# A change to a kernel

A Trainium2 kernel in Tile. Each change is traced through the code before it is run; then its result is given, and at the end why.

## The inputs

From the reference program:

~~~python
D_MODEL = 1024
BATCH = 1
SEQ = 1024
DEPTH = 2
HEAD_DIM = 64
N_A_LAYERS = DEPTH // 2
N_B_LAYERS = DEPTH - N_A_LAYERS
MEM_LEN = 256
MEM_HEADS = 4
MEM_W = MEM_HEADS * HEAD_DIM
CONV_W = D_MODEL - MEM_W
CONV_K = 31
NSA_HEADS = (D_MODEL - MEM_W) // HEAD_DIM
NSA_W = NSA_HEADS * HEAD_DIM
NSA_KV_GROUPS = 2
HEADS_PER_GROUP = NSA_HEADS // NSA_KV_GROUPS
CMP_L = 32
CMP_STRIDE = 16
CMP_HID = 256
SEL_L = 64
N_SEL = 16
WIN = 512
Q_BLOCK = 128
D_FF = 4 * D_MODEL
KV_W = 6 * NSA_KV_GROUPS * HEAD_DIM
A_IN_W = 2 * CONV_W + MEM_W
B_IN_W = NSA_W + MEM_W + 3 * NSA_HEADS
kernel_name = 'yoco_conformer_nsa_hybrid'
_drawn_inputs = setup_inputs
def setup_inputs(seed: int = 0) -> dict:
    key = jax.random.key(seed)
    ks = iter(jax.random.split(key, 32))
    def w(shape, fan_in):
        return jax.random.normal(next(ks), shape, jnp.float32) * fan_in ** -0.5
    def gain(shape):
        return 1.0 + 0.1 * jax.random.normal(next(ks), shape, jnp.float32)
    def bias(shape):
        return 0.01 * jax.random.normal(next(ks), shape, jnp.float32)
    return {
        'x': jax.random.normal(next(ks), (BATCH, SEQ, D_MODEL), jnp.float32),
        'mem': jax.random.normal(next(ks), (BATCH, MEM_LEN, D_MODEL), jnp.float32),
        'norm_mix_g': gain((DEPTH, D_MODEL)),
        'norm_mlp_g': gain((DEPTH, D_MODEL)),
        'mem_norm_g': gain((D_MODEL,)),
        'w_mem_kv': w((DEPTH, D_MODEL, 2 * MEM_W), D_MODEL),
        'mem_q_norm_g': gain((DEPTH, HEAD_DIM)),
        'mem_k_norm_g': gain((DEPTH, HEAD_DIM)),
        'w_out': w((DEPTH, D_MODEL, D_MODEL), D_MODEL),
        'w_mlp_in': w((DEPTH, D_MODEL, D_FF), D_MODEL),
        'w_mlp_out': w((DEPTH, D_FF, D_MODEL), D_FF),
        'a_w_in': w((N_A_LAYERS, D_MODEL, A_IN_W), D_MODEL),
        'a_b_glu': bias((N_A_LAYERS, 2 * CONV_W)),
        'a_dw': w((N_A_LAYERS, CONV_K, CONV_W), CONV_K),
        'a_dw_b': bias((N_A_LAYERS, CONV_W)),
        'a_ln_g': gain((N_A_LAYERS, CONV_W)),
        'a_ln_b': bias((N_A_LAYERS, CONV_W)),
        'b_w_in': w((N_B_LAYERS, D_MODEL, B_IN_W), D_MODEL),
        'b_gate_b': bias((N_B_LAYERS, 3 * NSA_HEADS)),
        'b_q_norm_g': gain((N_B_LAYERS, HEAD_DIM)),
        'kv_norm_g': gain((D_MODEL,)),
        'w_kv': w((D_MODEL, KV_W), D_MODEL),
        'k_norm_g': gain((3, HEAD_DIM)),
        'cmp_pe_k': 0.1 * jax.random.normal(next(ks), (CMP_L, HEAD_DIM), jnp.float32),
        'cmp_pe_v': 0.1 * jax.random.normal(next(ks), (CMP_L, HEAD_DIM), jnp.float32),
        'cmp_w1_k': w((CMP_L * HEAD_DIM, CMP_HID), CMP_L * HEAD_DIM),
        'cmp_w2_k': w((CMP_HID, HEAD_DIM), CMP_HID),
        'cmp_w1_v': w((CMP_L * HEAD_DIM, CMP_HID), CMP_L * HEAD_DIM),
        'cmp_w2_v': w((CMP_HID, HEAD_DIM), CMP_HID),
    }
def setup_inputs(seed=0):
    import zlib
    import numpy as np
    out = dict(_drawn_inputs(seed))
    spreads = {}
    factors = {'mem_norm_g': 6.467,
     'mem_q_norm_g': 8.0,
     'mem_k_norm_g': 8.0,
     'a_b_glu': 8.0,
     'a_dw_b': 5.399,
     'a_ln_b': 8.0,
     'b_gate_b': 28.633,
     'b_q_norm_g': 8.0,
     'kv_norm_g': 3.464,
     'k_norm_g': 8.0,
     'cmp_pe_k': 8.0,
     'cmp_pe_v': 3.608}
    for name, (base, spread) in spreads.items():
        noise = np.random.default_rng([zlib.crc32(name.encode()), seed]).standard_normal(out[name].shape)
        drawn = base * np.exp(spread * noise) if base else spread * noise
        out[name] = __import__('jax').numpy.asarray(drawn.astype(out[name].dtype))
    for name, factor in factors.items():
        out[name] = (out[name] * factor).astype(out[name].dtype)
    return out
~~~

## The kernel

This version passes the check below. Parts that the changes do not touch are left out, as marked.

~~~python
import heapq
from contextlib import ExitStack
import concourse.bass as bass
import concourse.tile as tile
from concourse import mybir
from concourse.masks import make_identity
F32 = mybir.dt.float32
F32R = mybir.dt.float32r
I32 = mybir.dt.int32
AF = mybir.ActivationFunctionType
ALU = mybir.AluOpType
AX = mybir.AxisListType
MIXORD1 = (0, 1, 2, 3, 6, 7, 4, 5)
NHID = 6
NRAW, NHL, NRAWA, NHLA, NPT = 3, 5, 3, 4, 3
NDVE, NDVEB, MAPOS = 22, 31, 1
NRM = 1
ZP, LOP = 0, (1, 3, 5)
WG = 2
MIXORD = (4, 5, 6, 7, 0, 1, 2, 3)
# ... lines 21 to 29 stand in the diff
NEG = -1e30
C_MIX0, C_MIX1, C_MLP0, C_MLP1, C_KV, C_MEM = 0, 8, 16, 24, 32, 40
C_BGLU, C_LNG, C_LNB, C_PEK, C_PEV, C_DWB = 48, 60, 66, 72, 88, 104
NCOLS = 110
R_MK, R_KN, R_GB = 0, 128, 320
NROWS, NQ = 356, 192
class K:
    def __init__(self):
        self.now = 0.0
        self.queue = []
        self.seq = 0
        self.running = False
    def pe(self, ns):
        self.now += ns
        if not self.running:
            self.run(self.now)
    def run(self, until):
        self.running = True
        while self.queue and self.queue[0][0] <= until:
            t, _, gen = heapq.heappop(self.queue)
            self.now = max(self.now, t)
            wait = next(gen, None)
            if wait is not None:
                self.start(gen, wait)
        self.running = False
# ... lines 55 to 57 left out
    def flush(self):
        self.run(float("inf"))
def mm3(k, ps, terms):
    nc = k.nc
    n = len(terms)
    for i, (lh, ll, rh, rl) in enumerate(terms):
        nc.tensor.matmul(ps, lhsT=lh, rhs=rh, start=(i == 0), stop=False)
        nc.tensor.matmul(ps, lhsT=lh, rhs=rl, start=False, stop=False)
        nc.tensor.matmul(ps, lhsT=ll, rhs=rh, start=False, stop=(i == n - 1))
    return 3 * n * ps.shape[-1] / 2.4
def split(nc, hi, lo, src, eng=None):
    return (nc.scalar.activation(hi, src, AF.Copy),
            (eng or nc.vector).tensor_tensor(lo, src, hi.bitcast(F32), op=ALU.subtract))
def rsqrt(nc, r, m, t):
    nc.vector.tensor_scalar(r.bitcast(I32), m.bitcast(I32), -0.5, 1597463007.0, op0=ALU.mult, op1=ALU.add)
    for _ in range(3):
        nc.vector.scalar_tensor_tensor(t, m, -0.5, r, op0=ALU.mult, op1=ALU.mult)
        nc.vector.tensor_mul(t, t, r)
        nc.vector.scalar_tensor_tensor(r, t, 1.5, r, op0=ALU.add, op1=ALU.mult)
def weight(k, src, scales=None, pool=None, raw=None):
    nc = k.nc
    n = src.shape[-1]
    if raw is None:
        raw = k.wpool.tile([P, 512], F32, tag="raw", name="raw", bufs=k.nraw)
        nc.sync.dma_start(raw[:, :n], src)
    hl = (pool or k.wpool).tile([P, 2, 512], F32R, tag="hl", name="hl", bufs=4 if pool else k.nhl)
    if scales is None:
        nc.scalar.activation(hl[:, 0, :n], raw[:, :n], AF.Copy)
        k.last_lo = k.lo_eng.tensor_tensor(hl[:, 1, :n], raw[:, :n], hl[:, 0, :n].bitcast(F32), op=ALU.subtract)
    else:
        w = n // len(scales)
        for i, g in enumerate(scales):
            s = slice(i * w, (i + 1) * w)
            nc.scalar.activation(hl[:, 0, s], raw[:, s], AF.Copy, scale=g)
            nc.vector.scalar_tensor_tensor(hl[:, 1, s], raw[:, s], g, hl[:, 0, s].bitcast(F32),
                                           op0=ALU.mult, op1=ALU.subtract)
    return hl[:, :, :n]
def weights(k, src, n, pool=None):
    out = []
    for a in range(0, src.shape[-1], 512):
        hl = weight(k, src[:, a:a + 512], pool=pool)
        out += [hl[:, :, j:j + n] for j in range(0, hl.shape[-1], n)]
    return out
def sq_add(k, acc, xk, first, eng=None):
    nc = k.nc
    if first:
        nc.scalar.activation(acc, xk, AF.Square)
    else:
        sq = k.tmp.tile([P, HF], F32, tag="sq", name="sq", bufs=2)
        nc.scalar.activation(sq, xk, AF.Square)
        (eng or nc.gpsimd).tensor_tensor(acc, acc, sq, op=ALU.add)
def col_stats(k, parts, n, eps, ps=None):
    nc = k.nc
    if ps is None:
        ps = k.psum.tile([P, HF], F32, tag=k.tag, name="ps_n", bufs=k.nps)
    for i, a in enumerate(parts):
# ... lines 114 to 116 left out
    r = k.tmp.tile([P, 4], F32, tag="nr", name="nr", bufs=2)
    m, t = ps[:, 4:8], ps[:, 8:12]
    nc.vector.tensor_scalar(m, ps[:, 0:4], 1.0 / n, eps, op0=ALU.mult, op1=ALU.add)
    rsqrt(nc, r, m, t)
    return r
def col_bcast(k, r, pr=None):
    if pr is None:
        pr = k.psum.tile([P, HF], F32, tag=k.tag, name="ps_r", bufs=k.nps)
# ... lines 125 to 132 left out
    for kt in range(KT):
# ... lines 134 to 162 left out
    ps = k.psum.tile([P, HF], F32, tag=k.tag, name="ps_dk", bufs=k.nps)[:, :nh * n].rearrange("p (h t) -> p h t", h=nh)
# ... lines 164 to 178 left out
def mem_kv(k, mp, zp, kv0, kv1, kvd, room):
    nc = k.nc
    mh = []
    for i in range(2):
        raw = mp.tile([P, 1024], F32, tag="mraw", name="mraw", bufs=2)
        nc.sync.dma_start(raw, k.i["memT"][i])
        for j in range(2):
            t = k.hid.tile([P, 2, 2, 256], F32R, tag="hid", name="mh", bufs=4)
# ... lines 187 to 201 left out
        pss = [k.psum.tile([P, HF], F32, tag="mm", name="ps_mkv", bufs=4) for _ in range(2)]
        for kt in range(KT):
# ... lines 204 to 215 left out
        nc.scalar.activation(kv, ps, AF.Copy, scale=rm[:, tt:tt + 1])
# ... lines 217 to 222 left out
    for i in range(2):
        raw = mp.tile([P, 1024], F32, tag="mraw", name="mraw", bufs=2)
        nc.sync.dma_start(raw, k.i["mem"][i])
        nc.scalar.activation(raw, raw, AF.Square, accum_out=ms[:, i:i + 1])
# ... lines 227 to 233 left out
    KS, V = kv1()
# ... lines 235 to 239 left out
def mem_queries(k, pool, h, mq):
    nc = k.nc
    w = sum((weights(k, k.i["a_wq"][j], 256, (None, pool)[j]) for j in range(2)), [])
    pss = [k.psum.tile([P, HF], F32, tag="mm", name="ps_tok", bufs=4) for _ in range(2)]
    for c in range(4):
        cs = slice(c * P, c * P + P)
        ps = pss[c // 2][:, c % 2 * 256:c % 2 * 256 + 256]
        k.pe(mm3(k, ps, [(h[kt][:, 0, cs], h[kt][:, 1, cs], w[kt][:, 0], w[kt][:, 1]) for kt in range(KT)]))
    yield
    queries(k, pool, [(slice(2 * b, 2 * b + 2), pss[b]) for b in range(2)], by_pair(mq), k.mqg[:, 0])
def mem_attention(k, mp, q, kv, bufs, dst, tag):
    nc = k.nc
    KS, V = kv
    b1, b2, b3, b4 = bufs
    def bank(name):
        return k.psum.tile([P, HF], F32, tag=tag, name=name, bufs=3 if tag == "s" else 4)
    def values(h, cp, pt):
        T = bank("ps_t").rearrange("p (k c t) -> p k c t", k=2, c=2)
        for kt in range(2):
            for c in range(2):
                nc.tensor.transpose(T[:, kt, c], pt[:, c, kt * P:(kt + 1) * P], k.ident)
        PT = []
        for kt in range(2):
            PT.append(mp.tile([P, 2, 256], F32R, tag="acc", name="PT", bufs=b3))
            split(nc, PT[kt][:, 0], PT[kt][:, 1], T[:, kt].rearrange("p c t -> p (c t)"))
        k.pe(430)
        yield 1300
        O = bank("ps_o")[:, :256]
        for kt in range(2):
# ... lines 269 to 275 left out
    for cp in range(2):
        for h in range(4):
            Q = query_stack(k, mp, bank("ps_q"), q[:, cp, h], "sq", b1)
            k.pe(214)
            yield 1200
# ... lines 281 to 284 left out
            nm = mp.tile([P, 2], F32, tag="nm2", name="nm", bufs=2)
            ls = mp.tile([P, 2], F32, tag="ls2", name="ls", bufs=2)
            nc.vector.tensor_reduce(nm, S, axis=AX.X, op=ALU.max, negate=True)
            pt = mp.tile([P, 2, 256], F32, tag="a", name="pt", bufs=b2)
            for c in range(2):
                nc.scalar.activation(pt[:, c], S[:, c], AF.Exp, bias=nm[:, c:c + 1], accum_out=ls[:, c:c + 1])
            nc.vector.reciprocal(ls, ls)
            if NRM == 0:
                nc.gpsimd.tensor_tensor(pt, pt, ls[:, :, None].to_broadcast([P, 2, 256]), op=ALU.mult)
            for c in range(2):
                if NRM == 1:
                    nc.scalar.activation(pt[:, c], pt[:, c], AF.Copy, scale=ls[:, c:c + 1])
                if NRM == 2:
                    nc.vector.tensor_scalar(pt[:, c], pt[:, c], ls[:, c:c + 1], None, op0=ALU.mult)
            k.pe(430)
            k.start(values(h, cp, pt), 4000)
            yield 1700
    yield 6000
def load_mix(k, act, src, kts, pool=None, tag="raw", bufs=2):
    for kt in kts:
        if pool is None:
            raw = act[kt][:, 1].bitcast(F32)
        else:
            raw = pool.tile([P, HF], F32, tag=tag, name="mix", bufs=bufs)
        k.nc.sync.dma_start(raw, src[:, kt])
        split(k.nc, act[kt][:, 0], act[kt][:, 1], raw)
def w_out(k, l, mix, x, resid, order):
    nc = k.nc
    acc = k.tmp.tile([P, HF], F32, tag="acc", name="acc", bufs=2)
    for o in range(0, KT, WG):
        rs, ps = [], []
        for i in range(WG):
            rs.append(k.tmp.tile([P, HF], F32, tag="a", name="rs", bufs=2))
            nc.sync.dma_start(rs[i], resid[:, o + i])
            ps.append(k.psum.tile([P, HF], F32, tag=k.tag, name="ps_wo", bufs=k.nps))
        for g, kts in ((order[0] // 4, order[:4]), (order[4] // 4, order[4:])):
            w = [weights(k, k.i["w_out"][l, o + i][:, 512 * g:512 * g + 512], P) for i in range(WG)]
            for kt in kts:
                for i in range(WG):
                    wh, wl = (w[i][kt % 4][:, x] for x in range(2))
                    nc.tensor.matmul(ps[i], lhsT=wh, rhs=mix[kt][:, 0], start=kt == order[0], stop=False)
                    nc.tensor.matmul(ps[i], lhsT=wh, rhs=mix[kt][:, 1], start=False, stop=False)
                    nc.tensor.matmul(ps[i], lhsT=wl, rhs=mix[kt][:, 0], start=False, stop=kt == order[-1])
        for i in range(WG):
            nc.vector.tensor_add(x[o + i], ps[i], rs[i])
            sq_add(k, acc, x[o + i], o + i == 0, nc.vector if o + i > 5 else None)
        k.pe(24 * WG * HF / 2.4)
    for o in range(KT):
        a, g = mix[order[o]], k.cols[:, (C_MLP0, C_MLP1)[l] + o:][:, 0:1]
        nc.scalar.activation(a[:, 0], x[o], AF.Copy, scale=g)
        nc.vector.scalar_tensor_tensor(a[:, 1], x[o], g, a[:, 0].bitcast(F32), op0=ALU.mult, op1=ALU.subtract)
    return inv_rms(k, acc)
def inv_rms(k, acc):
    ps = k.psum.tile([P, HF], F32, tag=k.tag, name="ps_n", bufs=k.nps)
    d = col_stats(k, [acc], 1024, 1e-6, ps)
    yield None
# ... lines 341 to 396 stand in the diff
    def __call__(self, mark, w):
        self.at += w
        with self.tc.issue_after(mark.ins):
            self.take(self.total * self.at / self.weight)
    def take(self, n):
        while self.done < n:
            self.done += next(self.steps)
def hidden(k, l, c, j, act, order, r, rms, dst, done):
    nc = k.nc
    h = [act[kt] for kt in order]
    if not r:
        next(rms)
    ps = k.psum.tile([P, HF], F32, tag=k.tag, name="ps_i", bufs=k.nps)
    for g in range(2):
        w = weights(k, k.i["w_mlp_in"][l, 2 * c + j][:, 512 * g:512 * g + 512], P)
        for kt in range(4 * g, 4 * g + 4):
            if kt:
                yield 3
            wh, wl = (w[kt % 4][:, x] for x in range(2))
            nc.tensor.matmul(ps, lhsT=wh, rhs=h[kt][:, 0], start=kt == 0, stop=False)
            nc.tensor.matmul(ps, lhsT=wh, rhs=h[kt][:, 1], start=False, stop=False)
            nc.tensor.matmul(ps, lhsT=wl, rhs=h[kt][:, 0], start=False, stop=kt == KT - 1)
    if not r:
        r.extend(rms)
    a = dst()
    nc.vector.scalar_tensor_tensor(a, ps, 0.0, r[0], op0=ALU.max, op1=ALU.mult)
    nc.scalar.activation(a, a, AF.Square)
    k.pe(24 * HF / 2.4)
    done(a)
    yield 3
class Seven:
    G = 2
    def __init__(self, k, l, x, act, orders, p1, more, slot, hd, cut):
        self.k, self.l, self.x, self.act, self.orders = k, l, x, act, orders
        self.p1, self.more, self.slot, self.hd, self.cut = p1, more, slot, hd, cut
        self.count, self.r, self.marks, self.ring, self.first = 0, ([], []), [], {"b": 0, "w": 0}, True
    def wout(self, c, j, oh):
        return self.k.i["w_mlp_out"][self.l, 2 * c + j][:, oh * 512:oh * 512 + 512]
    def leaf(self):
        self.count += 1
        n = self.count % NHID
        p, b = (self.k.hid, 4) if n < 4 else (self.more, NHID - 4)
        return p.tile([P, 2, HF], F32R, tag="hid", name="leaf", bufs=b)
    def tile(self, c, j, hf, rms, hs):
        k, nc = self.k, self.k.nc
        def done(a):
            if c in self.cut:
                nc.sync.dma_start(self.hd[c, j], a)
            hs.append(self.leaf())
            _, m = split(nc, hs[-1][:, 0], hs[-1][:, 1], a)
            self.marks.append((m, k.last_lo))
        return hidden(k, self.l, c, j, self.act[hf], self.orders[hf], self.r[hf], rms,
                      lambda: k.tmp.tile([P, HF], F32, tag="a", name="a", bufs=2), done)
    def product(self, cs, hs, oh, js, into):
        k, nc = self.k, self.k.nc
        ws = [(weights(k, self.wout(c, j, oh), P), hs[2 * y + j]) for y, c in enumerate(cs) for j in js]
        for i in range(4):
            ps = k.psum.tile([P, HF], F32, tag=k.tag, name="ps_mo", bufs=k.nps)
            t = mm3(k, ps, [(w[i][:, 0], w[i][:, 1], h[:, 0], h[:, 1]) for w, h in ws])
            into(i, ps)
            k.pe(t)
            yield 3 * len(ws)
    def outs(self, cs, hf, hs, after=None):
        nc, x = self.k.nc, self.x
        def add(oh):
            def into(i, ps):
                o = 4 * oh + i
                nc.vector.tensor_add(x[hf][o], x[hf][o], ps)
                if after:
                    after(o)
            return into
        def sum1(i, ps):
            if self.first:
                nc.scalar.activation(self.p1[i], ps, AF.Copy)
            else:
                nc.vector.tensor_add(self.p1[i], self.p1[i], ps)
        if cs[0] in self.cut:
            yield from self.product(cs, hs, 0, (0,), sum1)
            self.first = False
            yield from self.product(cs, hs, 0, (1,), add(0))
        else:
            yield from self.product(cs, hs, 0, (0, 1), add(0))
            yield from self.product(cs, hs, 1, (0, 1), add(1))
    def plain(self, groups, hf, rms, after=None):
        ahead = NHID - 2 * self.G
        hs = [[] for _ in groups] + [None]
        todo = [[self.tile(c, j, hf, rms, h) for c in cs for j in range(2)] for cs, h in zip(groups, hs)] + [[]]
        for s in todo[0]:
            yield from s
        for n, cs in enumerate(groups):
            for s in todo[n + 1][:ahead]:
                yield from s
            yield from self.outs(cs, hf, hs[n], after if n + 1 == len(groups) else None)
            for s in todo[n + 1][ahead:]:
                yield from s
    def pairs(self, cs, rms):
        k = self.k
        out = []
        for c in cs:
            t = self.slot(4 + self.ring["b"] % 4, [P, 2, HF], F32, "b2")
            self.ring["b"] += 1
            for j in range(2):
                list(hidden(k, self.l, c, j, self.act[1], self.orders[1], self.r[1], rms, lambda: t[:, j], lambda a: None))
            out.append(t)
        return out
    def late(self, pool, psum, cs, b2, chains, after, sizes, kept=None):
        k, nc, x, slot = self.k, self.k.nc, self.x, self.slot
        add, sub = ALU.add, ALU.subtract
        def tile(tag):
            return pool.tile([P, HF], F32, tag=tag, name=tag, bufs=sizes[tag])
        ops = []
        for c, t in zip(cs, b2):
            b11, b21 = (tile("b1") for _ in range(2))
            for j, b in enumerate((b11, b21)):
                nc.sync.dma_start(b, self.hd[c, j])
            a11, a12, a21, a22 = (tile("wr") for _ in range(4))
            for a, (j, oh) in ((a21, (0, 1)), (a22, (1, 1)), (a11, (0, 0)), (a12, (1, 0))):
                nc.sync.dma_start(a, self.wout(c, j, oh))
            b12, b22 = t[:, 0], t[:, 1]
            s1, t2 = tile("ws"), tile("bt")
# ... lines 517 to 521 left out
            sv(a11, s1, a11, op=sub)
            te(b12, b22, b12, op=sub)
            te(b21, b21, t2, op=sub)
            sv(a12, a12, a11, op=sub)
            if kept is not None:
                for d, o in zip(kept(c), (s1, a12, b11, b22)):
                    nc.sync.dma_start(d, o)
            ops.append({6: (a11, t2), 7: (a21, b12), 4: (a22, b21), 5: (s1, b11), 3: (a12, b22)})
        for chain in chains:
            ps = [psum.tile([P, HF], F32, tag="mm", name="ps_mo", bufs=6) for _ in range(4)]
            for z, (p, hf, o) in enumerate(chain):
                ws, bs = [], []
                for op in ops:
                    ws.append(slot(self.ring["w"] % 4, [P, 2, HF], F32R, "wl"))
                    self.ring["w"] += 1
                    split(nc, ws[-1][:, 0], ws[-1][:, 1], op[p][0], nc.gpsimd)
                    bs.append(self.leaf())
                    split(nc, bs[-1][:, 0], bs[-1][:, 1], op[p][1])
                for i in range(4):
                    m = slice(i * P, i * P + P)
                    for y in range(self.G):
                        for q, (u, v) in enumerate(((0, 0), (0, 1), (1, 0))):
                            nc.tensor.matmul(ps[i], lhsT=ws[y][:, u, m], rhs=bs[y][:, v], start=z + y + q == 0,
                                             stop=y == self.G - 1 and q == 2, skip_group_check=z > 0)
                    nc.vector.tensor_add(x[hf][o + i], x[hf][o + i], ps[i])
# ... lines 547 to 564 stand in the diff
    more = None
    acc = k.psum.tile([P, HF], F32, tag="ca", name="ca", bufs=1)
    for lag in range(31):
        src, w = v[:, 32 - lag:32 - lag + HF], taps[:, i, lag:lag + 1]
        if lag == 0:
            nc.vector.tensor_scalar(acc, src, w, k.cols[:, C_DWB + i:C_DWB + i + 1], op0=ALU.mult, op1=ALU.add)
        elif lag < nd:
            nc.vector.scalar_tensor_tensor(out if lag == 30 else acc, src, w, acc, op0=ALU.mult, op1=ALU.add)
        elif lag == nd:
            more = pool.tile([P, HF], F32, tag="cmore", name="cmore", bufs=1)
            nc.scalar.activation(more, src, AF.Copy, scale=w)
        else:
            pr = pool.tile([P, HF], F32, tag="cprod", name="cprod", bufs=2)
            nc.scalar.activation(pr, src, AF.Copy, scale=w)
            nc.gpsimd.tensor_tensor(more, more, pr, op=ALU.add)
    if more is not None:
        nc.vector.tensor_add(out, acc, more)
    if i == 0:
        nc.gpsimd.tensor_copy(csum, out)
    else:
        nc.gpsimd.tensor_tensor(csum, csum, out, op=ALU.add)
def layer0(k, act, later, finish, dst, kvd, m0d, room, act_b):
    nc, tc = k.nc, k.tc
    h = act
    with ExitStack() as left:
        lp = left.enter_context(tc.tile_pool(name="mkv0", bufs=1, side="left"))
        kv = (lp.tile([P, 4, 256], F32R, name="KS0"), lp.tile([P, 2, 4, P], F32R, name="V0"))
        ep = left.enter_context(tc.tile_pool(name="early", bufs=1, side="left"))
        zp = left.enter_context(tc.tile_pool(name="mkvz", bufs=1, side="left"))
        mqp = left.enter_context(tc.tile_pool(name="mq0", bufs=1, side="left"))
        def half(i, hf, w, v):
            a = ep.tile([P, HF], F32, tag="glu", name="glu", bufs=1)
            for part in range(2):
                ps = k.psum.tile([P, HF], F32, tag="s", name="ps_a", bufs=3)
                k.pe(mm3(k, ps, [(w[part][kt][:, 0], w[part][kt][:, 1], h[hf][kt][:, 0], h[hf][kt][:, 1]) for kt in range(KT)]))
                nc.scalar.activation((a, ps)[part], ps, (AF.Identity, AF.Tanh)[part],
                                     bias=k.bgh[:, 6 * part + i:6 * part + i + 1], scale=0.5)
            nc.vector.scalar_tensor_tensor(v, ps, 1.0, a, op0=ALU.add, op1=ALU.mult)
        def first(i, pr):
            ws[i] = [weights(k, k.i["a_w"][part * 6 + i], P, pr if part and i else None) for part in range(2)]
            vA = ep.tile([P, 32 + HF], F32, tag="vA", name="vA", bufs=3)
            nc.gpsimd.memset(vA[:, 0:32], 0.0)
            half(i, 0, ws[i], vA[:, 32:])
            return vA
        ws = {}
        with tc.tile_pool(name="xfront", bufs=1, side="right") as xp:
            def load(hf):
                x, acc = [], [xp.tile([P, HF], F32, tag="facc", name="facc", bufs=4) for _ in range(2)]
                for kt in range(KT):
                    x.append(xp.tile([P, HF], F32, tag="x", name="x", bufs=15))
                    nc.sync.dma_start(x[kt], k.i["x"][hf, :, kt])
                    if kt < 2:
                        nc.scalar.activation(acc[kt], x[kt], AF.Square)
                        continue
                    sq = xp.tile([P, HF], F32, tag="fsq", name="fsq", bufs=2)
                    nc.scalar.activation(sq, x[kt], AF.Square)
                    j = 1 if kt in (3, 6) else 0
                    (nc.gpsimd if j else nc.vector).tensor_tensor(acc[j], acc[j], sq, op=ALU.add)
                return norm_steps(k, h[hf], x, acc, C_MIX0, lo=nc.gpsimd)
# ... lines 624 to 626 left out
            next(mkv)
            next(na)
# ... lines 629 to 631 left out
            nc.vector.tensor_scalar(qg, qg, 0.125, None, op0=ALU.mult)
            next(na, None)
            next(mkv)
            h[1].extend(act_b())
            vA0 = first(0, None)
            nb = load(1)
            next(nb)
            next(nb, None)
            next(mkv)
            k.flush()
        vB, cvs, csum, taps = later()
        pr = left.enter_context(tc.tile_pool(name="pair", bufs=1, side="right"))
# ... lines 644 to 649 left out
        for what, i in zip(ORDER[::2], map(int, ORDER[1::2])):
            if what == "F":
                last = finish(cvs, csum)
                next(last)
            elif what == "G":
                marks = next(last)
            elif what == "N":
                with ExitStack() as after:
                    for m in marks:
                        after.enter_context(tc.issue_after(m.ins))
                    next(mqs, None)
# ... lines 661 to 683 left out
def conv_norm(k, mix, cvs, csum, early, order):
    nc = k.nc
    ps = k.psum.tile([P, HF], F32, tag=k.tag, name="ps_mu", bufs=k.nps)
    nc.tensor.matmul(ps, lhsT=k.ones, rhs=csum, start=True, stop=True)
    acc = csum
    for n, i in enumerate(order):
# ... lines 690 to 694 left out
        t = csum if n == 0 else k.tmp.tile([P, HF], F32, tag="acc" if n == 3 else "a", name="csq", bufs=2)
        if n == 3:
            acc = t
# ... lines 698 to 704 left out
    k.marks = [mark] if early else []
# ... lines 706 to 719 left out
def proj(k, h, srcs, scol, n=256):
# ... lines 721 to 723 left out
    kt = 0
    for src in srcs:
        parts = src.shape[-1] // n
        hl = weight(k, src, [k.cols[:, scol + kt + j:scol + kt + j + 1] for j in range(parts)])
        for c in range(4):
            cs = slice(c * P, c * P + P)
            at = c % per * n
            ps = pss[c // per][:, at:at + n]
            for j in range(parts):
                wh, wl = (hl[:, x, j * n:(j + 1) * n] for x in range(2))
# ... lines 734 to 748 left out
    for cs, ps in pss:
# ... lines 750 to 761 left out
def kv_c(k, h):
    nc = k.nc
    pss = [k.psum.tile([P, HF], F32, tag="b", name="ps_kc", bufs=2) for _ in range(2)]
    for s in range(4):
        kt = 2 * s
        w = weight(k, k.i["w_kvc"][s], [k.cols[:, C_KV + kt + j:C_KV + kt + j + 1] for j in range(2)])
        for which in range(2):
            for j in range(2):
                a = slice(j * 256 + which * P, j * 256 + which * P + P)
                first, last = kt + j == 0, kt + j == KT - 1
# ... lines 772 to 776 left out
def compress(k, pool, ps, hf, which, tail, B, scr):
# ... lines 778 to 780 left out
    for g in range(2):
# ... lines 782 to 786 left out
        for o in range(2):
            es = pe[:, 8 * o:8 * o + 8]
# ... lines 789 to 803 left out
    ps = k.psum.tile([P, HF], F32, tag="b", name="ps_c", bufs=2)[:, :256]
# ... lines 805 to 828 left out
def cmp_kv(k, cp, h, hf, slot, KcS, Vc, hTA, tail):
    nc = k.nc
    pss = kv_c(k, h)
    B = [slot(j, [P, 8, 2, 64], F32R, "B") for j in range(2)]
# ... lines 833 to 835 left out
    steps = compress(k, cp, pss[0], hf, 0, tail, B, scr)
# ... lines 837 to 843 left out
    ps = k.psum.tile([P, HF], F32, tag="b", name="ps_c2", bufs=2)[0:64, 0:64]
    for j in range(2):
        nc.tensor.matmul(ps, lhsT=hT[:, j], rhs=w2[:, 0, j], start=(j == 0), stop=(j == 1))
# ... lines 847 to 851 left out
    ps = k.psum.tile([P, HF], F32, tag="b", name="ps_dc", bufs=2)[:, 0:64]
# ... lines 853 to 861 left out
    for g in range(2):
        hd = cp.tile([P, 2, 2, 64], F32, tag="kn", name="hd")
# ... lines 864 to 869 left out
        ps = k.psum.tile([P, HF], F32, tag="b", name="ps_c3", bufs=2)[:, 0:64]
# ... lines 871 to 874 left out
def kv_tok(k, h, hf, cp, b, Kd, Vd):
# ... lines 876 to 889 left out
    KS = cp.tile([P, 2, HF], F32R, tag="stK", name="stK")
# ... lines 891 to 899 left out
        ps = k.psum.tile([P, HF], F32, tag="a", name="ps_dk", bufs=4)
# ... lines 901 to 921 left out
def nsa(k, pool, psum, hf, q, mq, gate, KcS, Vc, masks, Kd, Vd, kvd, pslot, mem_dst, out, feed):
# ... lines 923 to 930 left out
    def bank():
        return psum.tile([P, HF], F32, tag="c", name="ps_s", bufs=k.nc_)
# ... lines 933 to 940 left out
    def mem_scores(Q, cp, h, KS, V):
# ... lines 942 to 946 left out
        nm, ls = (t[:, 0] for t in small()[:2])
        nc.vector.tensor_reduce(nm, S, axis=AX.X, op=ALU.max, negate=True)
# ... lines 949 to 954 left out
    def scores(Q, c, g, j, KS, V):
# ... lines 956 to 959 left out
        nm, ls, r, f = small()
        sm = pool.tile([P, 2, 256], F32, tag="sm", name="sm", bufs=3)
        win0 = 1024
        last = KS[:, win0 + c * P:win0 + c * P + P + 64]
# ... lines 964 to 989 left out
        if c % 4 == 0:
            both = KS[:, 0:2 * win0].rearrange("p (a t) -> p a t", a=2)[:, :, c * P:c * P + P + 64]
# ... lines 992 to 1040 left out
    def values(blocks, twice, dst):
        O = psum.tile([P, HF], F32, tag="o", name="ps_o", bufs=1)[:, :256]
        first = True
        for x in range(0, len(blocks), 2):
            two = blocks[x:x + 2]
# ... lines 1046 to 1053 left out
            PT = pool.tile([P, 2, 512], F32R, tag="PT", name="PT", bufs=NPT)
            nc.scalar.activation(PT[:, 0, :w], Tv[:, :w], AF.Copy)
            last = x + 2 >= len(blocks)
# ... lines 1057 to 1061 left out
            for y, (_, v) in enumerate(two):
                s = slice(y * 256, y * 256 + 256)
                both = s.stop <= m
# ... lines 1065 to 1073 left out
    def units():
        KS = pool.tile([P, 4, 256], F32R, tag="KS", name="KSm", bufs=1)
# ... lines 1076 to 1081 left out
        for g in range(2):
            KS = pool.tile([P, 2 * 1024 + 64], F32R, tag="KS", name="KS", bufs=1)
# ... lines 1084 to 1091 left out
    todo = units()
# ... lines 1093 to 1103 left out
def attention(k, hf, x, acc, act, slot, pslot, gate, KcS, Vc, hTA, tail, masks, mixd, kvd, Kd, Vd, between):
    nc, tc, ins = k.nc, k.tc, k.i
    h = act
    with tc.tile_pool(name=f"psa{hf}", bufs=1, space=bass.MemoryType.PSUM) as k.psum, \
            tc.tile_pool(name=f"lay2{hf}", bufs=1, side="right") as lay, \
            tc.tile_pool(name=f"wa{hf}", bufs=1, side="right") as k.wpool:
        lay.tile([P, 40], F32, name="lay2")
        with tc.tile_pool(name=f"na{hf}", bufs=1, side="right") as k.tmp:
            k.start(norm_steps(k, h, x, [acc], None))
            k.flush()
        with tc.tile_pool(name=f"pa{hf}", bufs=1, side="right") as cp:
            steps = cmp_kv(k, cp, h, hf, slot, KcS, Vc, hTA, tail)
# ... lines 1116 to 1135 left out
    with tc.tile_pool(name=f"lay4{hf}", bufs=1, side="right") as lay, \
            tc.tile_pool(name=f"nsa{hf}", bufs=1, side="right") as pool, \
            tc.tile_pool(name=f"psn{hf}", bufs=1, space=bass.MemoryType.PSUM) as psum:
        lay.tile([P, 40], F32, name="lay4")
        nsa(k, pool, psum, hf, q, mq, gate, KcS[hf], Vc[hf], masks, Kd, Vd, kvd, pslot, mem_dst(mixd, hf), mixd[hf], feed)
def build(tc, ins, out):
# ... lines 1142 to 1144 left out
    k.nraw, k.nhl, k.tag, k.lo_eng = NRAW, NHL, "mm", nc.gpsimd
    def pool(es, name, side="left"):
        return es.enter_context(tc.tile_pool(name=name, bufs=1, side=side))
    def lay(es, size, name, side="left"):
        if size:
            pool(es, name, side).tile([P, size // 4], F32, name=name)
    def psum_pool(name):
        return tc.tile_pool(name=name, bufs=1, space=bass.MemoryType.PSUM)
    with ExitStack() as es:
        cp = pool(es, "const")
        dram = es.enter_context(tc.tile_pool(name="scr", bufs=1, space=bass.MemoryType.DRAM))
        k.cols = cp.tile([P, NCOLS], F32, name="cols")
        k.rows = cp.tile([P, NROWS], F32, name="rows")
        nc.sync.dma_start(k.cols, ins["cols"])
# ... lines 1159 to 1162 left out
        halves = cp.tile([P, 24], F32, name="halves")
        k.bgh, k.lngh, k.lnbh = halves[:, 0:12], halves[:, 12:18], halves[:, 18:24]
        nc.vector.tensor_scalar(halves, k.cols[:, C_BGLU:C_BGLU + 24], 0.5, None, op0=ALU.mult)
        k.mqg = cp.tile([P, 3, 64], F32, name="qg")
        k.kng = k.rows[:, R_KN + 64:R_KN + 192].rearrange("p (b d) -> p b d", b=2)
        xs = dram.tile([2, P, KT, HF], F32, name="xs")
        mixd = dram.tile([2, P, KT, HF], F32, name="mixd")
        kvd = dram.tile([P, 2048], F32, name="kvd")
        Kd = dram.tile([P, 2, 2, 1024], F32, name="Kd")
        Vd = dram.tile([P, 2, 2, 8, P], F32, name="Vd")
        k.wpool = pool(es, "w")
        k.hid = pool(es, "hid")
        k.tmp = pool(es, "tmp")
        k.rpool = k.tmp
        lay(es, 832, "lay0")
        ap = pool(es, "act")
        def act_tiles(hf):
            return [ap.tile([P, 2, HF], F32R, tag=f"act{hf}{kt}", name=f"act{hf}{kt}", bufs=1) for kt in range(KT)]
        def slots(p, name):
            return lambda j, shape, dtype, nm: p.tile(shape, dtype, tag=f"{name}{j}", name=nm, bufs=1)
        pslot = [slots(ap, f"act{hf}") for hf in range(2)]
        act = [act_tiles(0), []]
        rest, cv = ExitStack(), ExitStack()
        def conv_out(hf):
            cp = pool(cv, f"cv{hf}", "right")
            return [cp.tile([P, HF], F32, name=f"conv{hf}{i}") for i in range(6)], cp.tile([P, HF], F32, name=f"csum{hf}")
        def later():
            rp = pool(rest, "vB", "right")
            kept.append([rp.tile([P, 32 + HF], F32, name=f"vB{i}") for i in range(6)])
            kept.extend(conv_out(0))
            kept.append(rp.tile([P, 6, 31], F32, name="taps"))
            return kept
        kept = []
        k.nps = 4
        psA = ExitStack()
        k.psum = psA.enter_context(psum_pool("ps0"))
        kl = K()
        kl.__dict__.update({n: v for n, v in k.__dict__.items() if n not in ("now", "queue", "seq", "running")})
        kl.tag, kl.nps = "s", 3
        def finish_conv(hf, cvs, csum):
            steps = conv_norm(kl, act[hf], cvs, csum, hf == 0, [i for i in (MIXORD0, MIXORD)[hf] if i < 6])
            next(steps)
            yield
            if hf == 0:
                next(steps, None)
            load_mix(k, act[hf], mixd[hf], (6, 7), kl.tmp, "a", 2)
            next(steps, None)
            yield kl.marks
        m0d = dram.tile([P, 3072], F32, name="m0d")
        layer0(k, act, later, lambda *a: finish_conv(0, *a), mem_dst(mixd, 0), kvd, m0d,
               lambda i: pslot[1](4 + i, [P, 2 * HF], F32, "mkvw"), lambda: act_tiles(1))
        vB, cvs, csum, taps = kept
        late = pool(es, "late")
# ... lines 1216 to 1221 left out
        lay(es, 768, "lay1")
        xp = pool(es, "x")
        xslot = [slots(xp, f"x{hf}") for hf in range(2)]
        def x_tiles(hf):
            ts = [xslot[hf](j, [P, 2, HF], F32, f"x{hf}{j}") for j in range(4)]
            return [ts[kt // 2][:, kt % 2] for kt in range(KT)]
        x = [x_tiles(0)]
        def acc_tile(kk):
            return kk.tmp.tile([P, HF], F32, tag="acc", name="acc", bufs=2)
        k.lo_eng = nc.gpsimd
        def after0(hf, acc):
            def after(o):
                if o == 0:
                    acc.append(acc_tile(k))
                nc.sync.dma_start(xs[hf, :, o], x[hf][o])
                sq_add(k, acc[0], x[hf][o], o == 0)
            return after
        ka = K()
        ka.nc, ka.tc, ka.i = nc, tc, ins
        ka.cols, ka.rows, ka.ident, ka.ones = k.cols, k.rows, k.ident, k.ones
        ka.mqg, ka.kng = k.mqg, k.kng
        ka.lo_eng = nc.vector
        ka.nraw, ka.nhl, ka.tag, ka.nps, ka.nc_, ka.nt_ = NRAWA, NHLA, "a", 4, 3, 2
        cv.close()
        r = w_out(k, 0, act[0], x[0], ins["x"][0], MIXORD0)
        cvs, csum = conv_out(1)
        mq = xslot[1](0, [P, 2, 4, P], F32, "mqB")
        kv = (xslot[1](1, [P, 4, 256], F32R, "KS0B"), xslot[1](2, [P, 2, 4, P], F32R, "V0B"))
        nc.sync.dma_start(mq, m0d[:, 0:1024].rearrange("p (a h f) -> p a h f", a=2, h=4))
# ... lines 1251 to 1266 stand in the diff
                list(finish_conv(1, cvs, csum))
            cv.close()
            rest.close()
# ... lines 1270 to 1289 stand in the diff
            load_mix(k, act[0], mixd[0], MIXORD, k.wpool, "raw", k.nraw)
            rms0 = w_out(k, 1, act[0], x[0], xs[0], MIXORD)
            m1.p1 = [k.tmp.tile([P, HF], F32, tag="acc" if i < 2 else "sq", name="p1", bufs=2) for i in range(4)]
            todo = m1.plain(groups, 0, rms0)
            feed.append(Feed(k, todo, 16 * 72 - 48, 8 * MEMHOP + 156 * HOP))
# ... lines 1295 to 1301 stand in the diff
        ps3 = es.enter_context(psum_pool("ps3"))
        with tc.tile_pool(name="wb", bufs=1, side="right") as wb:
            ka.psum, ka.wpool, ka.tmp, ka.tag, ka.nps = ps3, k.wpool, wb, "mm", 6
            ka.nraw, ka.nhl = NRAW, NHL
            load_mix(ka, act[1], mixd[1], MIXORD1)
            rms1 = iter(list(w_out(ka, 1, act[1], x[1], xs[1], MIXORD1)))
        list(feed[0].steps)
        def after1(p, i):
            for hf, o in {6: ((0, i),), 4: ((0, 4 + i),), 5: ((1, 4 + i),), 3: ((1, i),)}.get(p, ()):
                nc.sync.dma_start(out[hf, :, o], x[hf][o])
        m1.lates(pool(es, "st", "right"), ps3, groups, rms1, CHAINS, after1, {"b1": 6, "wr": 11, "ws": 3, "bt": 3})
        k.flush()
def pack(inputs):
    import numpy as np
    g = {n: np.asarray(a) for n, a in inputs.items()}
    c = np.ascontiguousarray
    def kin(w):
        n = w.shape[1] // 128
        return c(w.reshape(8, 128, n, 128).transpose(2, 1, 0, 3).reshape(n, 128, 1024))
    def ktok(w, per):
        n = w.shape[1]
        return c(w.reshape(-1, per, 128, n).transpose(0, 2, 1, 3).reshape(-1, 128, per * n))
    def col(v):
        return v.reshape(-1, 128).T
# ... lines 1326 to 1338 left out
    return {
# ... lines 1340 to 1345 left out
        "w_mlp_in": np.stack([kin(g["w_mlp_in"][l]) for l in range(L)]),
        "w_mlp_out": c(g["w_mlp_out"].reshape(L, 32, 128, 1024)),
# ... lines 1348 to 1354 left out
def kernel(**inputs):
# ... lines 1356 to 1359 left out
    arrays, ins = {}, {}
    for name, a in pack(inputs).items():
        arrays[f"in_{name}_dram"] = a
        ins[name] = nc.dram_tensor(f"in_{name}_dram", a.shape, mybir.dt.from_np(a.dtype), kind="ExternalInput").ap()
    out = nc.dram_tensor("out_0_dram", (2, P, KT, HF), F32, kind="ExternalOutput").ap()
    with tile.TileContext(nc, schedule_with_timeline_sim=True) as tc:
        build(tc, ins, out)
# ... lines 1367 to 1369 left out
~~~

## The check

Each version is built for the chip and then run in the instruction-level simulator with its race detector on. The run must end, and the outputs must be finite and agree with the reference within bounds. A version can fail by a data race, a semaphore race, a deadlock, NaN or inf, wrong values, a read of memory that it has not written, or a refusal by the build. The simulator fills memory that was never written with NaN and refuses most reads of bytes that still belong to an earlier tile. Tile gives a tile its slot at its first write; tiles of one tag take their slots in the order in which the code first writes them, while other ready work may be reordered; a deadlock over slots is found when the kernel is built. The race detector takes semaphore waits and drains, with what follows from them, as order. Queue order serves between TensorE's matmuls and transposes, except in the row-tile case below; on another engine it does not order a compute instruction's write after an earlier compute instruction's read, whatever the distance. It also counts as data races, when nothing orders them, two engines on one PSUM bank and 32-partition quadrant, reads included; two matmuls from different row tiles of one tiling mode into one bank and quadrant; and two Pool instructions in which different Q7 cores both read or both write the same 16 partitions, the cores being counted from each operand's start partition. A wait on an engine's compute instruction covers its earlier compute instructions. Most reads of SBUF or PSUM bytes last written under another tensor's name are refused, padding included.

## Change 1, to the kernel above

~~~diff
--- before.py
+++ after.py
@@ -21,9 +21,10 @@
 MIXORD0 = (0, 1, 2, 3, 4, 5, 6, 7)
 SUBP = (0, 2)
 ORDER = "B0A1M0X0B1A2A3B2A4B3A5B4B5F0M1Z0G0N1"
-MQB, HELD = 2, 2
+MQB = 2
 HOP, MEMHOP, AHEAD = 1, 3, 192
-MB = (1, 3, 4, 6, 8, 9)
+MB = (3,7,10,13,17,20)
+PLAIN, HELDM = 8, 96
 P = 128
 KT = 8
 HF = 512
@@ -341,56 +342,6 @@
     r = k.rpool.tile([P, HF], F32, tag="diag", name="r", bufs=1)
     k.nc.scalar.activation(r, col_bcast(k, d, ps), AF.Copy)
     yield r
-def mlp(k, l, x, act, rms, after, order, held=0):
-    nc = k.nc
-    h = [act[kt] for kt in order]
-    NC = 16
-    marks, r = [], []
-    def proj_in(c):
-        hs = []
-        both = c == 0 and k.nps == 4
-        for js in ((0, 1),) if both else ((0,), (1,)):
-            ps = [k.psum.tile([P, HF], F32, tag=k.tag, name="ps_i", bufs=k.nps) for _ in js]
-            for g in range(2):
-                w = [weights(k, k.i["w_mlp_in"][l, 2 * c + j][:, 512 * g:512 * g + 512], P) for j in js]
-                for kt in range(4 * g, 4 * g + 4):
-                    for p_, w_ in zip(ps, w):
-                        wh, wl = (w_[kt % 4][:, x] for x in range(2))
-                        nc.tensor.matmul(p_, lhsT=wh, rhs=h[kt][:, 0], start=kt == 0, stop=False)
-                        nc.tensor.matmul(p_, lhsT=wh, rhs=h[kt][:, 1], start=False, stop=False)
-                        nc.tensor.matmul(p_, lhsT=wl, rhs=h[kt][:, 0], start=False, stop=kt == KT - 1)
-                if c == js[0] == 0:
-                    if g:
-                        r.extend(rms)
-                    else:
-                        next(rms)
-            for p_ in ps:
-                hs.append(k.hid.tile([P, 2, HF], F32R, tag="hid", name="hid", bufs=4))
-                a = k.tmp.tile([P, HF], F32, tag="a", name="a", bufs=2)
-                nc.vector.scalar_tensor_tensor(a, p_, 0.0, r[0], op0=ALU.max, op1=ALU.mult)
-                nc.scalar.activation(a, a, AF.Square)
-                _, m = split(nc, hs[-1][:, 0], hs[-1][:, 1], a)
-            k.pe(24 * len(js) * HF / 2.4)
-        marks.append((m, k.last_lo))
-        return hs
-    def proj_out(c, hs, last):
-        for oh in range(2):
-            ws = [weights(k, k.i["w_mlp_out"][l, 2 * c + j][:, oh * 512:oh * 512 + 512], P) for j in range(2)]
-            for i in range(4):
-                o = 4 * oh + i
-                ps = k.psum.tile([P, HF], F32, tag=k.tag, name="ps_mo", bufs=k.nps)
-                t = mm3(k, ps, [(ws[j][i][:, 0], ws[j][i][:, 1], hs[j][:, 0], hs[j][:, 1]) for j in range(2)])
-                nc.vector.tensor_add(x[o], x[o], ps)
-                if last:
-                    after(o)
-                k.pe(t)
-    cur = proj_in(0)
-    for c in range(NC):
-        nxt = proj_in(c + 1) if c + 1 < NC else None
-        if c == NC - held:
-            yield marks
-        proj_out(c, cur, c == NC - 1)
-        cur = nxt
 class Feed:
     def __init__(self, k, steps, total, weight):
         self.tc, self.steps, self.total, self.weight, self.done, self.at = k.tc, steps, total, weight, 0, 0
@@ -547,18 +498,43 @@
                     if after:
                         after(p, i)
                 k.pe(12 * self.G * HF / 2.4)
-    def add_p1(self, i):
-        for hf, o in ((0, i), (0, i + 4), (1, i), (1, i + 4)):
+    def add_p1(self, i, halves=(0, 1)):
+        for hf, o in [(hf, o) for hf in halves for o in (i, i + 4)]:
             self.k.nc.gpsimd.tensor_tensor(self.x[hf][o], self.x[hf][o], self.p1[i], op=ALU.add)
-    def lates(self, pool, psum, groups, rms, chains, after, sizes, kept=None):
+    def fifth(self, cs, kept):
+        k, nc, x = self.k, self.k.nc, self.x
+        ws, hs = ([], []), ([], [])
+        for z in range(2):
+            for c in cs:
+                ws[z].append(weight(k, kept(c)[z]))
+                raw = k.wpool.tile([P, 512], F32, tag="raw", name="raw", bufs=k.nraw)
+                nc.sync.dma_start(raw, kept(c)[2 + z])
+                hs[z].append(self.leaf())
+                split(nc, hs[z][-1][:, 0], hs[z][-1][:, 1], raw)
+        for two in ((0, 1), (2, 3)):
+            ps = [k.psum.tile([P, HF], F32, tag=k.tag, name="ps_mo", bufs=k.nps) for _ in two]
+            for z in range(2):
+                for i, p_ in zip(two, ps):
+                    m = slice(i * P, i * P + P)
+                    for y in range(self.G):
+                        w, h = ws[z][y], hs[z][y]
+                        for q, (u, v) in enumerate(((0, 0), (0, 1), (1, 0))):
+                            nc.tensor.matmul(p_, lhsT=w[:, u, m], rhs=h[:, v], start=z + y + q == 0,
+                                             stop=y == self.G - 1 and q == 2, skip_group_check=z > 0)
+                    o = (4, 0)[z] + i
+                    nc.vector.tensor_add(x[1][o], x[1][o], p_)
+                    k.pe(3 * self.G * HF / 2.4)
+                    yield 3 * self.G
+    def lates(self, pool, psum, groups, rms, chains, after, sizes, kept=None, sums=None):
         cur = self.pairs(groups[0], rms)
         for g, cs in enumerate(groups):
             last = g + 1 == len(groups)
             nxt = None if last else self.pairs(groups[g + 1], rms)
             self.late(pool, psum, cs, cur, chains, after if last else None, sizes, kept)
-            if 0 < g < 5:
-                self.add_p1(g - 1)
+            for hf, i in (sums or PSUMS)[g]:
+                self.add_p1(i, hf)
             cur = nxt
+PSUMS = [[]] + [[((0, 1), i)] for i in range(4)] + [[]] * 3
 CHAINS = (((6, 1, 0), (7, 1, 4), (4, 0, 4)), ((5, 1, 4), (3, 1, 0)))
 def conv(k, i, v, taps, out, csum, pool, nd):
     nc = k.nc
@@ -1251,16 +1227,25 @@
         nc.sync.dma_start(kv[0].bitcast(F32), m0d[:, 1024:2048].rearrange("p (h t) -> p h t", h=4))
         nc.sync.dma_start(kv[1].bitcast(F32), m0d[:, 2048:3072].rearrange("p (t h d) -> p t h d", t=2, h=4))
         k.start(mem_attention(k, k.tmp, mq, kv, (2, 2, 2, 1), mem_dst(mixd, 1), "s"), 20000)
-        acc = []
-        rest0 = mlp(k, 0, x[0], act[0], r, after0(0, acc), MIXORD0, HELD)
-        marks = next(rest0)
+        more = pool(es, "hid2")
+        acc, acc1 = [], []
+        hd0, sd, hd = (dram.tile([16, n, P, HF], F32, name=nm) for n, nm in ((2, "hd0"), (4, "sd"), (2, "hd")))
+        groups = [(c, c + 1) for c in range(0, 16, 2)]
+        whole, cut = groups[:PLAIN // 2], groups[PLAIN // 2:]
+        def kept(c):
+            return [sd[c, j] for j in range(4)]
+        p1p = [ExitStack() for _ in range(2)]
+        p1 = [pool(p1p[i // 2], f"p1{i}").tile([P, HF], F32, name=f"p1{i}") for i in range(4)]
+        m0 = Seven(k, 0, x, act, (MIXORD0, MIXORD), p1, more, pslot[0], hd0, range(PLAIN, 16))
+        todo = Feed(k, m0.plain(cut + whole, 0, r), 0, 1)
+        todo.take(48 * 16 + 24 * PLAIN + 24 * 16 - HELDM)
         k.flush()
         x.append(x_tiles(1))
         nsa_masks(k, *masks)
         nc.gpsimd.tensor_scalar(KcS[0][:, :, 32:64], k.ident[:, 0:64].rearrange("p (a b) -> p a b", a=2), 0.0, None,
                                 op0=ALU.mult)
         for i in range(6):
-            with tc.issue_after(marks[MB[i]][0].ins), tc.issue_after(marks[MB[i]][1].ins):
+            with tc.issue_after(m0.marks[MB[i]][0].ins), tc.issue_after(m0.marks[MB[i]][1].ins):
                 conv(k, i, vB[i], taps, cvs[i], csum, None, NDVEB)
         with tc.high_priority():
             with tc.tile_pool(name="ln1", bufs=1, side="right") as kl.tmp:
@@ -1270,20 +1255,31 @@
             with tc.tile_pool(name="wo", bufs=1, side="right") as kl.wpool:
                 kl.tmp, kl.rpool, kl.lo_eng, kl.nraw, kl.nhl = k.tmp, k.tmp, k.lo_eng, NRAW, NHL
                 r = iter(list(w_out(kl, 0, act[1], x[1], ins["x"][1], MIXORD)))
-        list(rest0)
+        list(todo.steps)
         psA.close()
         k.psum = es.enter_context(psum_pool("ps2"))
         k.nps = 2
+        def after(p, i):
+            if p in (6, 4):
+                after0(0, acc)({6: i, 4: 4 + i}[p])
+        with psum_pool("ps20") as ps3, tc.tile_pool(name="st0", bufs=1, side="right") as st:
+            n = len(cut)
+            m0.lates(st, ps3, cut, r, CHAINS[:1], after, {"b1": 6, "wr": 8, "ws": 3, "bt": 3}, kept,
+                     [[]] + [[((0, 1)[:1 + i // 2], i) for i in range(4) if i * (n - 2) // 4 + 1 == g] for g in range(1, n)])
+            k.flush()
+        p1p[1].close()
         def attend(hf, acc, between):
             attention(ka, hf, x[hf], acc, act[hf], xslot[hf], pslot[hf], gate, KcS, Vc, hTA, tail, masks, mixd, kvd, Kd,
                       Vd, between)
         attend(0, acc[0], lambda: None)
-        acc = []
-        list(mlp(k, 0, x[1], act[1], r, after0(1, acc), MIXORD))
+        for i, cs in enumerate(cut):
+            list(m0.fifth(cs, kept))
+            if i in (1, 2):
+                m0.add_p1(i - 1, (1,))
+        list(m0.plain(whole, 1, None, after0(1, acc1)))
         k.flush()
-        hd = dram.tile([16, 2, P, HF], F32, name="hd")
-        groups = [(c, c + 1) for c in range(0, 16, 2)]
-        m1 = Seven(k, 1, x, act, (MIXORD, MIXORD1), None, pool(es, "hid2"), pslot[0], hd, range(16))
+        p1p[0].close()
+        m1 = Seven(k, 1, x, act, (MIXORD, MIXORD1), None, more, pslot[0], hd, range(16))
         feed = []
         def between():
             act[0], x[0] = act_tiles(0), x_tiles(0)
@@ -1295,7 +1291,7 @@
             feed[0].take(AHEAD)
             feed[0].total, feed[0].done = feed[0].total - AHEAD, 0
             return feed[0]
-        attend(1, acc[0], between)
+        attend(1, acc1[0], between)
         act[1], x[1] = act_tiles(1), x_tiles(1)
         feed[0].take(16 * 72 - 48 - AHEAD)
         ka.rpool = pool(es, "rb", "right")
~~~

### Trace

1. The hunks in order.
 - Constants: `HELD` goes, `MB` becomes (3,7,10,13,17,20), and `PLAIN, HELDM = 8, 96` are new.
 - `mlp` is removed. Layer 0's MLP must now come from `Seven`.
 - `add_p1` takes `halves`. `fifth` is new (tags raw, hl, hid, PSUM mm). `lates` takes `sums`, with `PSUMS` as its default.
 - `build`, first part: `more` opens earlier. New are DRAM `hd0`, `sd`, `hd`, four p1 pools on the left side, `m0`, and its feed `todo`. Conv ordering now goes through `m0.marks`.
 - `build`, second part: `list(todo.steps)`, then `m0.lates` in `ps20`/`st0` with slots from `pslot[0]`. Then come `attend(0)`, `fifth`, `plain(whole, 1)` and `m1`.

2. Step count of `todo`. One `hidden` yields 3 seven times and 3 at the end, 24 in all. 32 tiles give 768. A cut group runs two products of 4 × 6 = 48, and four groups make 192. A whole group runs two products of 4 × 12 = 96, and four make 384. The total is 1344, and `take` stops at 1344 - 96 = 1248. The last group's `outs` is exactly 96, so at the pause every `hidden` of half 0 has been emitted. Half 0's `r` (tag diag, one buffer) has no later reader when half 1's `w_out` makes its own. No cycle arises there.

3. Marks. `done` appends one entry per tile, 32 in all, and the largest index in `MB` is 20. `k.last_lo` is set by `weight` with `scales is None`, which the MLP weights use. All the entries are emitted before the conv loop, so they exist.

4. Leaves. `ahead` is 6 - 4 = 2, so at most 4 + 2 leaves live together. `leaf` sends counts 4 and 5 modulo 6 to `more` (2 buffers) and the rest to `k.hid` (4). Leaf 7 takes leaf 1's slot after group 0's `outs`, which is emitted before it. Leaf 10 takes leaf 4's slot under the same condition. The ring holds.

5. Weights and PSUM. `product` with js (0,1) holds four hl tiles of five. `ps0` has mm 4, s 3, ca 1. Later `ps2` has 2 banks and `ps20` has mm 6, eight in total. `fifth` takes two mm tiles at a time, and `k.nps` is 2. These fit.

6. Is the arithmetic whole? `CHAINS[:1]` adds P6 to x[1][i], P6+P7 to x[1][4+i] and P6+P7+P4 to x[0][4+i]. `kept` stores s1, a12, b11, b22. `fifth` multiplies s1 with b11 into x[1][4+i], then accumulates a12 with b22 into x[1][i]. These are the pairs that `ops` names for 5 and 3, and the targets are those of the second chain. `sd` is written before `fifth` reads it, and `hd0[c, j]` for c in 8..15 is written in `done` before `late` reads it. The lines that form s1 are left out, but `s1` and `b11` are what `ops` uses.

7. The p1 sums, with n = 4. i*2//4+1 gives 1,1,2,2. At g=1, i=0 and 1 go to half 0 only. At g=2, i=2 and 3 go to both halves. Half 1's 0 and 1 follow in the `fifth` loop at i = 1 and 2. Each of the sixteen additions happens once. p12 and p13 close after that, on top of the left side. p10 and p11 close after `fifth`. The pools nest.

8. `after` on the last group: p=6 saves x[0][i], whose P1 additions were emitted at g=1 and 2. p=4 saves x[0][4+i] after its last addition. The first call has o=0, so `acc` is filled before `acc[0]` is read.

9. Slots of `pslot[0]`. `pairs` asks for `self.slot(4 + self.ring["b"] % 4, ...)`, that is tags act04..act07. `late` asks for `slot(self.ring["w"] % 4, ...)`, that is act00..act03. Each has `bufs=1`. The tiles in `act[0]` hold the same tags: `ap.tile(..., tag=f"act{hf}{kt}", bufs=1)`, created once at `act = [act_tiles(0), []]`. Their half-0 MLP readers are all emitted by then, so is the slot free? Only if nothing touches those tiles afterwards.

10. The next use. After `m0.lates` come `k.flush()`, `p1p[1].close()`, the `def attend`, and `attend(0, acc[0], lambda: None)`, which passes `act[hf]`. Nothing between assigns `act[0]`; the only `act[0] = act_tiles(0)`, in `between()`, runs during half 1. So `attention` gets the old eight tiles. There `h = act`, then `norm_steps(k, h, x, [acc], None)`, then `cmp_kv(k, cp, h, ...)`. The inside of `norm_steps` is left out, but `h` is its output in `layer0`, where `h[hf][kt]` feeds the matmuls, and `kv_c(k, h)` takes it here.

11. What that does to slots. A tile's release depends on all its accessors, so old act00 is released only after attention's accesses. The first "wl" tile, tag act00, needs the only slot of that tag at its first write, the `split` in `late`. The same holds for act04 with the first "b2" tile, first written in `hidden` by `nc.vector.scalar_tensor_tensor(a, ps, ...)`.

12. Can attention's accesses go first? `norm_steps` reads `x[0]` and `acc[0]`. `acc[0]` is filled by `sq_add` in `after`, after the last group's additions of `ps`, whose matmuls read the "wl" tiles. So wl waits for the release of act00, the release waits for attention, and attention waits for wl. That closes the cycle, with no timing in it.

13. Comparison within the code: before `attend(1)`'s inner MLP, `between` renews `act[0]` and `x[0]`; before `m1`'s late work, `act[1], x[1] = act_tiles(1), x_tiles(1)` renews the others. `act[1]` is not touched by `pslot[0]`, so `plain(whole, 1)` is sound.

14. Space: `more` (8 KiB) and p1 (8 KiB) now live through more phases. The whole total cannot be formed from the printed lines, so a refusal for space stays possible but unshown.

15. Weighing. Arithmetic, rings, banks and marks close. The slot cycle of steps 9 to 12 is certain on every schedule, and it should be met while the kernel is built, before any value or race can be seen. Forecast: deadlock over the act0 slots. A lesser possibility is that the reuse shows up as stale data under another tile's name.

Verdict before the run: it deadlocks (chance of passing: 4 in 100).

### Result

The version deadlocked.

~~~text
DeadlockException: Deadlock detected!
Tile gelu_7806 (needed by I-7807, InstDMACopy from kernel.py::811) is waiting for a slot of tag 'x02' of pool 'x' (bufs=1); all of that tag's slots are held by x02_2554.
Tile gelu_13287 (needed by I-13288, InstDMACopy from kernel.py::811) is waiting for a slot of tag 'x12' of pool 'x' (bufs=1); all of that tag's slots are held by x12_5427.
Tile b1_6956 (needed by I-6958, InstDMACopy from kernel.py::462) is waiting for a slot of tag 'b1' (without tag= or offset=, a tile's tag is its name) of pool 'st0' (bufs=6); all of that tag's slots are held by b1_6604, b1_6605, b1_6630, b1_6631, b1_6930, b1_6931.
Tile wl_6700 (needed by I-6701, InstActivation from kernel.py::70) is waiting for a slot of tag 'act02' of pool 'act' (bufs=1); all of that tag's slots are held by act02_96.
Tile wl_6660 (needed by I-6661, InstActivation from kernel.py::70) is waiting for a slot of tag 'act00' of pool 'act' (bufs=1); all of that tag's slots are held by act00_94.
Tile wl_6706 (needed by I-6707, InstActivation from kernel.py::70) is waiting for a slot of tag 'act03' of pool 'act' (bufs=1); all of that tag's slots are held by act03_97.
Tile wl_6666 (needed by I-6667, InstActivation from kernel.py::70) is waiting for a slot of tag 'act01' of pool 'act' (bufs=1); all of that tag's slots are held by act01_95.
Tile b2_6304 (needed by I-6340, InstTensorScalarPtr from kernel.py::373) is waiting for a slot of tag 'act04' of pool 'act' (bufs=1); all of that tag's slots are held by act04_98.
Tile ps_i_6380 (needed by I-6386, InstMatmult from kernel.py::367) is waiting for a slot of tag 'mm' of pool 'ps2' (bufs=2); all of that tag's slots are held by ps_i_6305, ps_i_6342.
Tile wr_6934 (needed by I-6940, InstDMACopy from kernel.py::465) is waiting for a slot of tag 'wr' (without tag= or offset=, a tile's tag is its name) of pool 'st0' (bufs=8); all of that tag's slots are held by wr_6608, wr_6610, wr_6611, wr_6634, wr_6636, wr_6637, wr_6936, wr_6937.
[cut]
~~~

## Trying a fix

Steps 9 to 12 found it: wl_6660 waits for act00_94 and b2_6304 for act04_98, original tiles still used by attend(0). The change inserted m0.lates before that call; act[0] needs fresh handles after it, as between() supplies before its later use.

~~~diff
--- before.py
+++ after.py
@@ -1272,4 +1272,5 @@
             attention(ka, hf, x[hf], acc, act[hf], xslot[hf], pslot[hf], gate, KcS, Vc, hTA, tail, masks, mixd, kvd, Kd,
                       Vd, between)
+        act[0] = act_tiles(0)
         attend(0, acc[0], lambda: None)
         for i, cs in enumerate(cut):
~~~

The old act0 tiles now end with half 0's MLP, so wl and b2 can take their slots; the fresh tiles are first written in attention, after those borrowers in program order. The tags and sizes stay the same, so no space is added. The x0 and b1 waits look downstream. A race or wrong value in the new lates or fifth path, hidden by the deadlock, remains possible. Chance of passing: 80 in 100.

The patched version passed the check.

The pass confirms that fresh `act[0]` handles close the cycle, and that the `x0` and `b1` waits needed no mending of their own; the patched version was not run on a chip. The added line cures the fault and gives up no part of the change. `between` already renews `act[0]` before `m1` uses it, so no second place needs mending. The race or wrong value that the forecast left open did not appear.

## Why change 1 failed

A slot is released only after every access to its tile, and a tile first written later under the same one-buffer tag must wait for that release. The rule comes from Tile's release rule, the code and the message. In the passing kernel no `pslot[0]` tile stood between layer 0's `mlp` and `attend(0)`, and `between` renewed `act[0]` before any work of `m1`.

On a chip. The build stops while the instructions are being ordered, so no program exists and nothing reaches a chip.

The trace in hindsight. Steps 9 to 12 decided it, and the message bears them out. Step 1 lists `hd` as new, but a removed line already makes it, and the change only makes it earlier. Step 7's "after that" is loose: `p1p[1].close()` stands after the last additions of p12 and p13 but before the `fifth` loop. Step 6 rested on left-out lines for s1, and step 10 on the left-out inside of `norm_steps`. The patched version's pass settles the doubt about space in step 14 for the build.

To carry over. When a change moves slot-borrowing work ahead of a phase that still uses tiles made earlier under the same one-buffer tags, check that those tiles are made anew in between, which serves where the phase writes them before it reads them. Without that, the borrower waits for the phase, and where the phase also needs the borrower's result, the wait is a cycle.
